# A change to a kernel

A Trainium2 kernel in Tile for eight cores. Each change is traced through the code before it is run; then its result is given, and at the end why.

## The inputs

From the reference program:

~~~python
D_MODEL = 2048
BATCH = 1
SEQ = 512
DEPTH = 1
D_MIX = D_MODEL
D_ATT = D_MIX // 2
D_RNN = D_MIX - D_ATT
N_Q_HEADS = 16
N_KV_GROUPS = 4
HEADS_PER_GROUP = N_Q_HEADS // N_KV_GROUPS
HEAD_DIM = D_ATT // N_Q_HEADS
D_KV = N_KV_GROUPS * HEAD_DIM
CMP_BLOCK = 32
CMP_STRIDE = 16
CMP_HIDDEN = 4 * HEAD_DIM
SEL_BLOCK = 64
SEL_TOP_N = 8
WINDOW = 512
Q_CHUNK = 128
N_BRANCH = 3
RNN_BLOCKS = 8
RNN_BLOCK_DIM = D_RNN // RNN_BLOCKS
CONV_WIDTH = 4
LRU_C = 8.0
D_FF = 4 * D_MODEL
EPS = 1e-6
NEG = -1e30
FORCE_SCORE = 1e9
SPLIT_SIZES = [D_ATT] + [D_KV] * 6 + [N_BRANCH * N_Q_HEADS, D_RNN, D_RNN]
D_IN = sum(SPLIT_SIZES)
SPLIT_POINTS = [int(v) for v in np.cumsum(SPLIT_SIZES)[:-1]]
kernel_name = "hymba_nsa_rglru_sandwich_adaln_block"
_first_inputs = setup_float32
_narrow_inputs = setup_float32
~~~

The reference program's inputs, by name, type and shape, before any split over the cores:

~~~text
x: bfloat16 [1, 512, 2048]
c: bfloat16 [1, 2048]
w_ada: bfloat16 [1, 2048, 12288]
b_ada: bfloat16 [1, 12288]
g_pre_mix: bfloat16 [1, 2048]
g_post_mix: bfloat16 [1, 2048]
g_pre_mlp: bfloat16 [1, 2048]
g_post_mlp: bfloat16 [1, 2048]
w_in: bfloat16 [1, 2048, 4656]
cmp_w1_k: bfloat16 [1, 2048, 256]
cmp_w2_k: bfloat16 [1, 256, 64]
cmp_pe_k: bfloat16 [1, 32, 64]
cmp_w1_v: bfloat16 [1, 2048, 256]
cmp_w2_v: bfloat16 [1, 256, 64]
cmp_pe_v: bfloat16 [1, 32, 64]
conv_w: bfloat16 [1, 4, 1024]
conv_b: bfloat16 [1, 1024]
w_rg_a: bfloat16 [1, 8, 128, 128]
b_rg_a: bfloat16 [1, 1024]
w_rg_x: bfloat16 [1, 8, 128, 128]
b_rg_x: bfloat16 [1, 1024]
lru_lambda: bfloat16 [1, 1024]
g_grp_att: bfloat16 [1, 1024]
g_grp_rnn: bfloat16 [1, 1024]
w_out: bfloat16 [1, 2048, 2048]
w_ff1: bfloat16 [1, 2048, 8192]
w_ff2: bfloat16 [1, 8192, 2048]
~~~

## The kernel

This version passes the check below.

~~~python
from concourse import mybir, bass
bf = mybir.dt.bfloat16
f32 = mybir.dt.float32
f32r = mybir.dt.float32r
ALU = mybir.AluOpType
AF = mybir.ActivationFunctionType
AX = mybir.AxisListType
G8 = [list(range(8))]
EPS = 1e-6
NEG = -1e30
def input_shard_spec():
    return {
        "w_ff1": (None, None, ("core_a", "core_b", "hbm")),
        "w_ff2": (None, ("core_a", "core_b", "hbm"), None),
    }
def kernel(tc, ins, outs):
    nc = tc.nc
    pid = nc.partition_id()
    V, A, PL, PE = nc.vector, nc.scalar, nc.gpsimd, nc.tensor
    loads, small = [], []
    later = lambda o, i: small.append((o, i))
    def load(out, in_, throttle=True):
        inst = nc.sync.dma_start(out=out, in_=in_)
        if throttle:
            if len(loads) >= 4:
                tc.add_manual_dep(
                    inst.ins, loads[-4].ins.name,
                    mybir.DependencyInfo(mybir.DependencyClass.Sync, mybir.DependencyReason.DATA),
                    reason="load window")
            loads.append(inst)
        if small and len(loads) > 12:
            nc.sync.dma_start(out=small[0][0], in_=small[0][1])
            small.pop(0)
        return inst
    with tc.sbuf_pool(name="sb", bufs=1) as sb, tc.sbuf_pool(name="wk", bufs=2) as wk, \
            tc.psum_pool(name="acc", bufs=3) as acc, tc.psum_pool(name="psm", bufs=3) as psm, \
            tc.psum_pool(name="pst", bufs=2) as pst:
        def c8(shape, name, dt=bf):
            return wk.tile(shape, dt, name=name, tag="c8", bufs=5)
        def x16(shape, dt, name, t):
            return wk.tile(shape, dt, name=name, tag="x16" + t, bufs=2)
        def kt2(shape, name, dt=bf):
            return wk.tile(shape, dt, name=name, tag="k2", bufs=6)
        def kt1(name):
            return wk.tile([128, 512], bf, name=name, tag="P", bufs=9)
        sload = lambda o, i: nc.sync.dma_start(out=o, in_=i)
        aload = lambda o, i: nc.scalar.dma_start(out=o, in_=i)
        def load_k(t, src, parts):
            n = 16 // parts
            for b in range(parts):
                load(t[:, b * n:(b + 1) * n], src[:, b * n:(b + 1) * n])
        craw = sb.tile([128, 16], bf, name="craw")
        sload(craw[:], ins["c"][0].rearrange("(p k) -> p k", k=16))
        wada = ins["w_ada"][0].rearrange("(p k) n -> p k n", k=16)
        def load_ada(a):
            t = c8([128, 16, 256], "ada")
            load_k(t, wada[:, :, bass.ds(pid * 256 + a * 2048, 256)], 4)
            return t
        ada = {1: load_ada(1)}
        para = sb.tile([128, 128], bf, name="para")
        bada = ins["b_ada"][0].rearrange("(a n) -> a n", a=6)
        cols = lambda nm: ins[nm][0].rearrange("(k p) -> k p", p=128)
        aload(para[0:6, :], bada[:, bass.ds(pid * 256, 128)])
        aload(para[6:12, :], bada[:, bass.ds(pid * 256 + 128, 128)])
        aload(para[12:28, :], cols("g_pre_mix"))
        parb = sb.tile([128, 128], bf, name="parb")
        for n, nm in enumerate(["g_post_mix", "g_pre_mlp", "g_post_mlp"]):
            later(parb[16 * n:16 * n + 16, :], cols(nm))
        later(parb[48:52, :], ins["conv_w"][0][:, bass.ds(pid * 128, 128)])
        for n, nm in enumerate(["conv_b", "b_rg_a", "b_rg_x", "lru_lambda", "g_grp_att", "g_grp_rnn"]):
            later(parb[52 + n:53 + n, :], ins[nm][:, bass.ds(pid * 128, 128)])
        later(parb[58:74, :], ins["cmp_pe_k"][0].rearrange("(a b) d -> a (b d)", b=2))
        later(parb[74:90, :], ins["cmp_pe_v"][0].rearrange("(a b) d -> a (b d)", b=2))
        xnat = x16([128, 4, 2048], bf, "xnat", "c")
        for i in range(4):
            for h in range(2):
                load(xnat[:, i, h * 1024:(h + 1) * 1024], ins["x"][0][i * 128:(i + 1) * 128, h * 1024:(h + 1) * 1024])
        win = ins["w_in"][0].rearrange("(k p) n -> p k n", p=128)
        wkv = c8([128, 16, 256], "wkv")
        load_k(wkv, win[:, :, bass.ds(pid * 256 + 1024, 256)], 4)
        ada[0] = load_ada(0)
        wxy = c8([128, 2, 16, 128], "wxy")
        load_k(wxy[:, 0], win[:, :, bass.ds(pid * 128 + 2608, 128)], 4)
        wq = wk.tile([128, 16, 128], bf, name="wq", tag="c4", bufs=2)
        load_k(wq, win[:, :, bass.ds(pid * 128, 128)], 4)
        wrg = sb.tile([128, 2, 128], bf, name="wrg")
        sload(wrg[:, 0, :], ins["w_rg_a"][0][bass.ds(pid, 1), :, :].rearrange("o a b -> (o a) b"))
        sload(wrg[:, 1, :], ins["w_rg_x"][0][bass.ds(pid, 1), :, :].rearrange("o a b -> (o a) b"))
        load_k(wxy[:, 1], win[:, :, bass.ds(pid * 128 + 3632, 128)], 4)
        wg = sb.tile([128, 16, 6], bf, name="wg")
        sload(wg[:], win[:, :, bass.ds(pid * 6 + 2560, 6)])
        Wq32 = c8([128, 16, 128], "wq32", f32r)
        ident = sb.tile([128, 128], bf, name="ident")
        PL.memset(ident[:], 0.0)
        PL.affine_select(out=ident[:], in_=ident[:], compare_op=ALU.not_equal, fill=1.0, base=0,
                         pattern=[[-1, 128]], channel_multiplier=1)
        cmask = sb.tile([128, 128], bf, name="cmask")
        cmaskc = sb.tile([128, 4, 32], bf, name="cmaskc")
        rv = sb.tile([128, 1], f32, name="rv")
        ones = sb.tile([128, 128], bf, name="ones")
        V.memset(ones[:], 1.0)
        J = sb.tile([128, 128], f32, name="J")
        onesf = sb.tile([128, 128], f32, name="onesf")
        V.memset(onesf[:], 1.0)
        gsel = sb.tile([128, 6], f32r, name="gsel")
        mhalf = sb.tile([128, 8], f32, name="mhalf")
        V.memset(mhalf[:], -0.5)
        def late_consts():
            PL.memset(cmask[:], 0.0)
            PL.affine_select(out=cmask[:], in_=cmask[:], compare_op=ALU.is_ge, fill=NEG, base=0,
                             pattern=[[-1, 128]], channel_multiplier=1)
            PL.memset(cmaskc[:], 0.0)
            PL.affine_select(out=cmaskc[:], in_=cmaskc[:], compare_op=ALU.is_ge, fill=NEG, base=-31,
                             pattern=[[128, 4], [-16, 32]], channel_multiplier=1)
            PL.memset(rv[:], 1.0)
            PL.affine_select(out=rv[:], in_=rv[:], compare_op=ALU.is_ge, fill=0.0, base=-31,
                             pattern=[[0, 1]], channel_multiplier=1)
            PL.memset(J[:], 0.0)
            for base in range(-112, 128, 16):
                PL.affine_select(out=J[:], in_=J[:], compare_op=ALU.not_equal, fill=1.0, base=base,
                                 pattern=[[-1, 128]], channel_multiplier=1)
            PL.memset(gsel[:].bitcast(f32), 0.0)
            for base in range(0, 128, 32):
                PL.affine_select(out=gsel[:].bitcast(f32), in_=gsel[:].bitcast(f32), compare_op=ALU.not_equal, fill=1.0, base=-base,
                                 pattern=[[-1, 6]], channel_multiplier=1)
        order = tc.manual_schedule(engines={mybir.EngineType.PE, mybir.EngineType.Activation, mybir.EngineType.DVE, mybir.EngineType.Pool})
        order.__enter__()
        cth = sb.tile([128, 16], f32, name="cth")
        A.activation(cth[:], craw[:], AF.Tanh, scale=0.5)
        cact = sb.tile([128, 16], bf, name="cact")
        V.scalar_tensor_tensor(cact[:], cth[:], 1.0, craw[:], ALU.add, ALU.mult)
        xT = [x16([128, 8, 512], f32r, f"xT{h}", "a") for h in range(2)]
        sq4 = sb.tile([128, 4], f32, name="sq4")
        junk = wk.tile([128, 2048], bf, name="junk", tag="c4", bufs=2)
        def xtile(i):
            for h in range(2):
                tp = acc.tile([128, 8, 128], bf, name="tpx", tag="acc") if h else psm.tile([128, 8, 128], bf, name="tpx", tag="S")
                for m in range(8):
                    PE.transpose(tp[:, m, :], xnat[:, i, (h * 8 + m) * 128:(h * 8 + m + 1) * 128], ident[:])
                V.tensor_copy(xT[h][:, 0:5, i * 128:(i + 1) * 128], tp[:, 0:5])
                A.copy(xT[h][:, 5:8, i * 128:(i + 1) * 128], tp[:, 5:8])
        def xk(k):
            return xT[k // 8][:, k % 8, :]
        ppa = pst.tile([128, 128], bf, name="ppa", tag="t")
        PE.transpose(ppa[:, 0:28], para[0:28, :], ident[0:28, 0:28])
        pca = sb.tile([128, 28], f32, name="pca")
        V.tensor_copy(pca[:], ppa[:, 0:28])
        gpm = pca[:, 12:28]
        def modvec(a, out):
            ps = pst.tile([128, 2], f32, name="psada", tag="t")
            for b in range(2):
                for k in range(16):
                    PE.matmul(ps[:, b:b + 1], ada[a][:, k, b * 128:(b + 1) * 128], cact[:, k:k + 1],
                              start=k == 0, stop=k == 15)
            V.scalar_tensor_tensor(out, ps[:], 0.5, pca[:, a:a + 7:6], ALU.mult, ALU.add)
        Wkv32 = x16([128, 16, 256], f32r, "wkv32", "c")
        Wr32 = x16([128, 2, 16, 128], f32r, "wr32", "b")
        kvr = x16([64, 8, 512], f32r, "kvr", "b")
        wg32 = sb.tile([128, 16, 32], f32r, name="wg32")
        PL.memset(wg32[:].bitcast(f32), 0.0)
        mine1 = sb.tile([128, 2], f32, name="mine1")
        mine0 = sb.tile([128, 2], f32, name="mine0")
        sc1 = sb.tile([128, 8, 2], f32, name="sc1")
        sh1 = sb.tile([128, 8, 2], f32, name="sh1")
        a1 = sb.tile([128, 16], f32, name="a1")
        shl = sb.tile([128, 16, 2], bf, name="shl")
        rs4 = sb.tile([128, 4], f32, name="rs4")
        rsb = kt2([128, 512], "rsb", f32)
        bias = sb.tile([128, 6], f32, name="bias")
        V.memset(bias[:, 5:6], 0.0)
        def proj(w, cn=128):
            ps = acc.tile([128, 512], f32, name="pacc", tag="acc")
            for k in range(16):
                PE.matmul(ps[0:cn, :], w(k), xk(k), start=k == 0, stop=k == 15)
            return ps
        def biasvec(w, j, cn=128):
            pb = pst.tile([128, 2], f32, name="pb", tag="t")
            for k in range(16):
                PE.matmul(pb[0:cn, :], w(k), shl[:, k, :], start=k == 0, stop=k == 15)
            V.tensor_reduce(bias[0:cn, j:j + 1], pb[0:cn, :], axis=AX.X, op=ALU.add)
        def rowscaled(ps, cn=128):
            t = kt2([128, 512], "tq", f32)
            V.tensor_tensor(t[0:cn, :], ps[0:cn, :], rsb[0:cn, :], ALU.mult)
            return t
        def wscale(dst, src, both=True):
            for k in range(16):
                if both and k % 8 in (1, 4, 6):
                    A.activation(dst[:, k, :], src[:, k, :], AF.Copy, scale=a1[:, k:k + 1])
                else:
                    V.tensor_scalar(dst[:, k, :], src[:, k, :], a1[:, k:k + 1], None, ALU.mult)
        modvec(1, mine1[:])
        with tc.collective(replica_groups=G8, shared_outs=[sc1[:], sh1[:], kvr[:]], sems=3) as cc:
            inc = cc.remote_dma_broadcast_einops(sc1[:], mine1[:], remote_sem=cc.sems[0], repeat="R p f -> S p R f")
            late_consts()
            cc.wait_inc(cc.sems[0], inc, acquire=[sc1[:]])
            for i in range(3):
                xtile(i)
            V.scalar_tensor_tensor(a1[:], sc1[:].rearrange("p r f -> p (r f)"), 1.0, gpm, ALU.add, ALU.mult)
            xtile(3)
            wscale(Wkv32, wkv, False)
            for i in range(4):
                A.activation(junk[:], xnat[:, i, :], AF.Square, accum_out=sq4[:, i:i + 1])
            ps0 = proj(lambda k: Wkv32[:, k, 0:128])
            modvec(0, mine0[:])
            inc = cc.remote_dma_broadcast_einops(sh1[:], mine0[:], remote_sem=cc.sems[1], repeat="R p f -> S p R f")
            V.tensor_scalar(rs4[:], sq4[:], 1.0 / 2048, EPS, ALU.mult, ALU.add)
            PL.tensor_tensor(rs4[:], rs4[:], mhalf[:, 0:4], ALU.pow)
            cc.wait_inc(cc.sems[1], inc, acquire=[sh1[:]])
            ps1 = proj(lambda k: Wkv32[:, k, 128:256])
            shf = sh1[:].rearrange("p r f -> p (r f)")
            V.tensor_copy(shl[:, :, 0], shf)
            V.tensor_tensor(shl[:, :, 1], shf, shl[:, :, 0], ALU.subtract)
            dgf = kt2([128, 512], "dgf", f32)
            for i in range(4):
                V.tensor_scalar(dgf[:, i * 128:(i + 1) * 128], ident[:], rs4[:, i:i + 1], None, ALU.mult)
            wscale(Wr32[:, 0], wxy[:, 0])
            pR = psm.tile([128, 512], f32, name="S", tag="S")
            for i in range(4):
                PE.matmul(pR[:, i * 128:(i + 1) * 128], onesf[:], dgf[:, i * 128:(i + 1) * 128], start=True, stop=True)
            for half_ in range(2):
                biasvec(lambda k: wkv[:, k, half_ * 128:half_ * 128 + 128], half_)
            V.tensor_copy(rsb[:], pR[:])
            t0 = rowscaled(ps0)
            t1 = rowscaled(ps1)
            kvs = x16([64, 8, 512], f32r, "kvs", "c")
            for half, t in ((0, t0), (1, t1)):
                for g in range(2):
                    s = (half * 2 + g) * 2
                    rows = slice(g * 64, g * 64 + 64)
                    A.activation(kvs[:, s, :], t[rows, :], AF.Identity, bias=bias[rows, half:half + 1])
                    V.tensor_scalar(kvs[:, s + 1, :], t[rows, :], bias[rows, half:half + 1], None, ALU.add)
            inc = cc.remote_dma_broadcast_einops(kvr[:], kvs[:], remote_sem=cc.sems[2], rearrange="R p S f -> S p R f")
            cc.wait_inc(cc.sems[2], inc, acquire=[kvr[:]])
        w1c, w2c = [], []
        for nm in "kv":
            t = c8([128, 16, 256], "w1" + nm)
            load_k(t, ins["cmp_w1_" + nm][0].rearrange("(k p) n -> p k n", p=128), 4)
            w1c.append(t)
            t = sb.tile([128, 2, 64], bf, name="w2" + nm)
            sload(t[:], ins["cmp_w2_" + nm][0].rearrange("(k p) n -> p k n", p=128))
            w2c.append(t)
        ada[2] = load_ada(2)
        xs = sb.tile([128, 2, 512], bf, name="xs")
        xrows = ins["x"][0].rearrange("(i r) c -> r i c", i=4)
        for n in range(8):
            sload(xs[n * 16:n * 16 + 16].rearrange("p h (i c) -> p (h i) c", i=2),
                  xrows[bass.ds(pid * 16, 16), :, n * 256:(n + 1) * 256])
        wscale(Wq32, wq)
        psx = proj(lambda k: Wr32[:, 0, k, :])
        biasvec(lambda k: wxy[:, 0, k, :], 2)
        xp = sb.tile([128, 516], bf, name="xp")
        V.memset(xp[:, 0:4], 0.0)
        t = rowscaled(psx)
        A.activation(xp[:, 4:516], t[:], AF.Identity, bias=bias[:, 2:3])
        ppb = pst.tile([128, 128], bf, name="ppb", tag="t")
        PE.transpose(ppb[:, 0:90], parb[0:90, :], ident[0:90, 0:90])
        pc = sb.tile([128, 90], f32, name="pc")
        V.tensor_copy(pc[:], ppb[:, 0:90])
        gpo, gpl, gpp = (pc[:, 16 * n:16 * n + 16] for n in range(3))
        convw, convb = pc[:, 48:52], pc[:, 52:53]
        lam, gatt, grnn = pc[:, 55:56], pc[:, 56:57], pc[:, 57:58]
        V.tensor_tensor(wg32[:, :, 0:6], wg[:], a1[:].unsqueeze(2).to_broadcast([128, 16, 6]), ALU.mult)
        pebf = sb.tile([128, 32], bf, name="pebf")
        V.tensor_copy(pebf[:], ppb[:, 58:90])
        cdiag = sb.tile([128, 4, 128], bf, name="cdiag")
        for k in range(4):
            V.tensor_scalar(cdiag[:, k, :], ident[:], convw[:, k:k + 1], None, ALU.mult)
        lt = sb.tile([128, 8], f32, name="lt")
        V.tensor_scalar(lt[:, 0:1], lam, -1.0, None, ALU.mult)
        V.tensor_tensor(lt[:, 1:2], lam, lt[:, 0:1], ALU.max)
        A.activation(lt[:, 2:3], lt[:, 1:2], AF.Exp, scale=-1.0)
        A.activation(lt[:, 3:4], lt[:, 2:3], AF.Ln, bias=1.0)
        psq = proj(lambda k: Wq32[:, k, :])
        wscale(Wr32[:, 1], wxy[:, 1])
        V.tensor_scalar(lt[:, 4:5], lt[:, 2:3], 1.0, -1.0, ALU.add, ALU.add)
        V.tensor_scalar(lt[:, 5:6], lt[:, 4:5], 0.0, None, ALU.is_equal)
        V.tensor_tensor(lt[:, 3:4], lt[:, 3:4], lt[:, 5:6], ALU.add)
        V.tensor_tensor(lt[:, 4:5], lt[:, 4:5], lt[:, 5:6], ALU.add)
        V.reciprocal(lt[:, 4:5], lt[:, 4:5])
        V.tensor_tensor(lt[:, 3:4], lt[:, 3:4], lt[:, 4:5], ALU.mult)
        V.tensor_tensor(lt[:, 3:4], lt[:, 3:4], lt[:, 2:3], ALU.mult)
        sp4 = sb.tile([128, 4], f32, name="sp4")
        V.tensor_scalar(lt[:, 6:7], lt[:, 0:1], 0.0, None, ALU.max)
        V.tensor_tensor(lt[:, 6:7], lt[:, 6:7], lt[:, 3:4], ALU.add)
        V.tensor_scalar(sp4[:, 0:1], lt[:, 6:7], 4.0, None, ALU.mult)
        V.tensor_scalar(sp4[:, 1:2], lt[:, 6:7], -4.0, None, ALU.mult)
        V.tensor_scalar(sp4[:, 2:3], lt[:, 6:7], -8.0, None, ALU.mult)
        hb = sb.tile([128, 2], f32, name="hb")
        V.tensor_scalar(hb[:], pc[:, 53:55], 0.5, None, ALU.mult)
        psc = acc.tile([128, 512], f32, name="psc", tag="acc")
        for k in range(4):
            PE.matmul(psc[:], cdiag[:, k, :], xp[:, 1 + k:513 + k], start=k == 0, stop=k == 3)
        xc = kt1("xc")
        V.tensor_scalar(xc[:], psc[:], convb, None, ALU.add)
        KC, VC, KS, VS, KW, VW = range(6)
        kvb = sb.tile([128, 2, 512], bf, name="kvb")
        vsb = sb.tile([64, 2, 512], bf, name="vsb")
        for n, b in enumerate((KC, VC)):
            V.tensor_copy(kvb[0:64, n, :], kvr[:, b, :])
            A.copy(kvb[64:128, n, 0:511], kvr[:, b, 1:512])
        biasvec(lambda k: wq[:, k, :], 4)
        qT = sb.tile([64, 2, 512], f32r, name="qT")
        t = rowscaled(psq)
        for h in range(2):
            V.tensor_scalar(qT[:, h, :], t[h * 64:h * 64 + 64, :], bias[h * 64:h * 64 + 64, 4:5], 0.125, ALU.add, ALU.mult)
        for n, b in enumerate((VS, VW)):
            A.copy(vsb[:, n, :], kvr[:, b, :])
        psg = acc.tile([128, 512], f32, name="pacc", tag="acc")
        def gates(ks):
            for k in ks:
                g = k % 4
                PE.matmul(psg[g * 32:g * 32 + 32, :], wg32[:, k, :], xk(k), start=k < 4, stop=k >= 12,
                          tile_position=(0, g * 32))
        gates(range(10))
        rtb = x16([128, 4096], f32, "rt", "c")
        rt = rtb[:, 0:2560].rearrange("p (a b) -> p a b", a=5)
        tr = []
        for b in range(2):
            ps = acc.tile([128, 512], f32, name="psr", tag="acc")
            PE.matmul(ps[:], wrg[:, b, :], xc[:], start=True, stop=True)
            t = rt[:, b, :]
            A.activation(t, ps[:], AF.Tanh, scale=0.5, bias=hb[:, b:b + 1])
            tr.append(t)
        gates(range(10, 16))
        biasvec(lambda k: wg[:, k, :], 5, 6)
        lth, la, le = rt[:, 2, :], rt[:, 3, :], rt[:, 4, :]
        A.activation(lth, tr[0], AF.Tanh, scale=sp4[:, 0:1], bias=sp4[:, 0:1])
        A.activation(la, tr[0], AF.Exp, scale=sp4[:, 1:2], bias=sp4[:, 1:2])
        A.activation(le, tr[0], AF.Exp, scale=sp4[:, 2:3], bias=sp4[:, 2:3])
        V.scalar_tensor_tensor(le, le, 1.0, lth, ALU.add, ALU.mult)
        A.activation(le, le, AF.Sqrt, scale=0.25)
        V.scalar_tensor_tensor(tr[1], tr[1], 1.0, xc[:], ALU.add, ALU.mult)
        gl = kt2([128, 512], "gl", f32r)
        V.tensor_tensor(gl[:], psg[:], rsb[:], ALU.mult)
        V.tensor_scalar(gl[:], gl[:], bias[:, 5:6], None, ALU.add)
        psy = proj(lambda k: Wr32[:, 1, k, :])
        biasvec(lambda k: wxy[:, 1, k, :], 3)
        ada[4] = load_ada(4)
        ada[3] = load_ada(3)
        mods = sb.tile([128, 8], f32, name="mods")
        MODS = (2, 4, 3, 5)
        def mod(n):
            modvec(MODS[n], mods[:, 2 * n:2 * n + 2])
        ona = sb.tile([128, 4, 128], bf, name="ona")
        ssq = [sb.tile([128, 4], f32, name=f"ssq{H}") for H in range(2)]
        junk = kt2([128, 1024], "junk")
        Pc = [sb.tile([128, 128], bf, name=f"Pc{h}") for h in range(4)]
        for h in range(4):
            PL.memset(Pc[h][:], 0.0)
        nm = sb.tile([128, 4, 6], f32, name="nm")
        sm = sb.tile([128, 4, 6], f32, name="sm")
        gt = sb.tile([128, 4, 6], f32, name="gt")
        UA = [(i, h, br) for i in range(4) for h, br in ((0, 1), (0, 2), (1, 1), (1, 2), (0, 0), (1, 0))]
        UB = [(i, h, br) for i in range(4) for h in range(2) for br in (1, 2, 0)]
        S_, P_, dg_, pt_, ptb_, pso_ = {}, {}, {}, {}, {}, {}
        def st_score(u):
            i, h, br = u
            N = (i + 1) * 128
            S = psm.tile([128, 512], f32, name="S", tag="S")
            kk = kvr[:, (KS, KW)[br - 1], 0:N] if br else kc[:]
            PE.matmul(S[:, 0:N if br else 32], qT[:, h, i * 128:i * 128 + 128], kk, start=True, stop=False)
            if br:
                PE.matmul(S[:, N - 128:N], ident[:], cmask[:], start=False, stop=True)
            else:
                PE.matmul(S[:, 0:31], ident[:], cmaskc[:, i, 0:31], start=False, stop=True)
            S_[u] = S
        def st_max(u):
            i, h, br = u
            n, idx = (i + 1) * 128 if br else 31, h * 3 + br
            V.reduce_max(nm[:, i, idx:idx + 1], S_[u][:, 0:n], axis=AX.X, negate=True)
        def st_exp(u):
            i, h, br = u
            n, idx = (i + 1) * 128 if br else 31, h * 3 + br
            p = kt1("P") if br else Pc[h * 2 + i % 2]
            A.activation(p[:, 0:n], S_[u][:, 0:n], AF.Exp, bias=nm[:, i, idx:idx + 1], accum_out=sm[:, i, idx:idx + 1])
            P_[u] = p
        def st_weights(i):
            V.reciprocal(sm[:, i, :], sm[:, i, :])
            V.tensor_tensor(sm[:, i, :], sm[:, i, :], gt[:, i, :], ALU.mult)
            for u in UB[6 * i:6 * i + 6]:
                _, h, br = u
                dg = wk.tile([128, 128], bf, name="dg", tag="dg", bufs=6)
                (V if i == 3 and br == 1 and h == 0 else PL).tensor_scalar(dg[:], ident[:], sm[:, i, h * 3 + br:h * 3 + br + 1], None, ALU.mult)
                dg_[u] = dg
        def st_pt(u):
            i, h, br = u
            pt = acc.tile([128, 512], f32, name="PT", tag="acc")
            for j in range(i + 1 if br else 1):
                PE.matmul(pt[:, j * 128:j * 128 + 128], P_[u][:, j * 128:j * 128 + 128], dg_[u][:], start=True, stop=True)
            pt_[u] = pt
        def st_copy(u):
            i, h, br = u
            n = (i + 1) * 128 if br else 128
            ptb = wk.tile([128, 512], bf, name="ptb", tag="ptb", bufs=4)
            if br == 1:
                V.tensor_copy(ptb[:, 0:n], pt_[u][:, 0:n])
            else:
                A.copy(ptb[:, 0:n], pt_[u][:, 0:n])
            ptb_[u] = ptb
        def st_pv(u):
            i, h, br = u
            nb = i + 1 if br else 1
            if h == 0 and br == 1:
                pso_[i] = pst.tile([128, 128], f32, name="pso", tag="t")
            for j in range(nb):
                vv = vn[:, br - 1, j, :] if br else vc[:]
                PE.matmul(pso_[i][:, h * 64:h * 64 + 64], ptb_[u][:, j * 128:j * 128 + 128], vv,
                          start=br == 1 and j == 0, stop=br == 0 and j == nb - 1)
            if h == 1 and br == 0:
                V.tensor_copy(ona[:, i, :], pso_[i][:])
                A.activation(junk[:, 0:128], pso_[i][:], AF.Square, accum_out=ssq[i // 2][:, i % 2:i % 2 + 1])
        LAG = 9
        def step(t):
            at = lambda L, n: L[n] if 0 <= n < 24 else None
            b = t - LAG
            for f, L, n in ((st_score, UA, t + 1), (st_pt, UB, b), (st_max, UA, t), (st_exp, UA, t - 1),
                            (st_copy, UB, b - 1), (st_pv, UB, b - 2)):
                u = at(L, n)
                if u is not None:
                    f(u)
            if t >= 8 and (t - 8) % 6 == 0 and (t - 8) // 6 < 4:
                st_weights((t - 8) // 6)
        step(-1)
        step(0)
        pg = pst.tile([128, 4, 6], f32, name="pg", tag="t")
        for i in range(4):
            PE.matmul(pg[:, i, :], gl[:, i * 128:(i + 1) * 128], gsel[:], start=True, stop=True)
        A.activation(gt[:], pg[:], AF.Tanh, scale=0.5)
        V.tensor_scalar(gt[:], gt[:], 0.5, 0.5, ALU.mult, ALU.add)
        for h in range(2):
            V.tensor_scalar(gt[:, 0, 3 * h:3 * h + 1], gt[:, 0, 3 * h:3 * h + 1], rv[:], None, ALU.mult)
        def gelu_in(t, y):
            V.tensor_tensor(t, y, y, ALU.mult)
            V.tensor_scalar(t, t, 0.044715, 1.0, ALU.mult, ALU.add)
            V.tensor_tensor(t, t, y, ALU.mult)
        def gelu_out(out, t, y):
            A.activation(t, t, AF.Tanh, scale=0.7978845608028654)
            V.scalar_tensor_tensor(out, t, 1.0, y, ALU.add, ALU.mult)
        PL.tensor_tensor(le, le, tr[1], ALU.mult)
        yb = kt1("yb")
        t = rowscaled(psy)
        A.activation(yb[:], t[:], AF.Identity, bias=bias[:, 3:4])
        step(1)
        psh = pst.tile([128, 2, 2, 32], f32, name="psh", tag="t")
        psb = pst.tile([128, 4], f32, name="psb", tag="t")
        hid = sb.tile([128, 2, 2, 32], bf, name="hid")
        PL.memset(hid[:], 0.0)
        for n, b in enumerate((KC, VC)):
            for hf in range(2):
                for jj in range(16):
                    PE.matmul(psh[:, n, hf, 0:31], w1c[n][:, jj, hf * 128:(hf + 1) * 128],
                              kvb[:, n, 2 * jj:2 * jj + 481:16], start=jj == 0, stop=jj == 15)
        ge = kt1("ge")
        gelu_in(ge[:], yb[:])
        A.activation(ge[:], ge[:], AF.Tanh, scale=0.7978845608028654)
        hr = tr[0]
        V.tensor_tensor_scan(hr, la, le, 0.0, ALU.mult, ALU.add)
        step(2)
        for n in range(2):
            for hf in range(2):
                for jj in range(16):
                    PE.matmul(psb[:, 2 * n + hf:2 * n + hf + 1], w1c[n][:, jj, hf * 128:(hf + 1) * 128],
                              pebf[:, n * 16 + jj:n * 16 + jj + 1], start=jj == 0, stop=jj == 15)
        bpe = sb.tile([128, 4], f32, name="bpe")
        V.tensor_copy(bpe[:], psb[:])
        V.tensor_tensor(hid[:, :, :, 0:31], psh[:, :, :, 0:31],
                        bpe[:].rearrange("p (a b) -> p a b", a=2).unsqueeze(3).to_broadcast([128, 2, 2, 31]), ALU.add)
        gh = sb.tile([128, 2, 2, 32], bf, name="gh")
        ghf, hidf = (t[:].rearrange("p a b c -> p (a b c)") for t in (gh, hid))
        geh = sb.tile([128, 128], bf, name="geh")
        gelu_in(geh[:], hidf)
        gelu_out(ghf, geh[:], hidf)
        pv = pst.tile([128, 2, 4, 64], bf, name="pv", tag="t")
        for n in range(2):
            for j in range(4):
                PE.transpose(pv[:, n, j, :], vsb[:, n, j * 128:(j + 1) * 128], ident[0:64, 0:64])
        vn = sb.tile([128, 2, 4, 64], bf, name="vn")
        kc = sb.tile([64, 32], f32r, name="kc")
        vc = sb.tile([128, 64], bf, name="vc")
        PL.memset(vc[:], 0.0)
        mod(0)
        mod(1)
        psk = pst.tile([128, 96], f32, name="psk", tag="t")
        for hf in range(2):
            PE.matmul(psk[0:64, 0:32], w2c[0][:, hf, :], gh[:, 0, hf, :], start=hf == 0, stop=hf == 1)
        for hf in range(2):
            PE.matmul(psk[0:32, 32:96], gh[:, 1, hf, :], w2c[1][:, hf, :], start=hf == 0, stop=hf == 1)
        V.tensor_copy(vn[:], pv[:])
        V.tensor_scalar(kc[:], psk[0:64, 0:32], 0.5, None, ALU.mult)
        V.tensor_scalar(vc[0:32, :], psk[0:32, 32:96], 0.5, None, ALU.mult)
        step(3)
        V.scalar_tensor_tensor(ge[:], ge[:], 1.0, yb[:], ALU.add, ALU.mult)
        orn = sb.tile([128, 512], bf, name="orn")
        V.scalar_tensor_tensor(orn[:], ge[:], 0.5, hr, ALU.mult, ALU.mult)
        osq = sb.tile([128, 512], bf, name="osq")
        PL.tensor_tensor(osq[:], orn[:], orn[:], ALU.mult)
        step(4)
        wo = c8([128, 2, 2048], "wo")
        for b in range(4):
            load(wo[:, b // 2, b % 2 * 1024:b % 2 * 1024 + 1024],
                 ins["w_out"][0][bass.ds(pid * 128 + b // 2 * 1024, 128), b % 2 * 1024:b % 2 * 1024 + 1024])
        ada[5] = load_ada(5)
        w1 = [x16([128, 8, 1024], bf, f"w1{h}", "a") for h in range(2)]
        w1v = ins["w_ff1"][0].rearrange("(k p) n -> p k n", p=128)
        for k in range(16):
            load(w1[k // 8][:, k % 8, :], w1v[:, k, :])
        step(5)
        mod(2)
        step(6)
        step(7)
        step(8)
        step(9)
        step(10)
        step(11)
        step(12)
        step(13)
        mod(3)
        for t in range(14, 17):
            step(t)
        modr = sb.tile([128, 8, 8], f32, name="modr")
        with tc.collective(replica_groups=G8, shared_outs=[modr[:]], sems=1) as cc:
            inc = cc.remote_dma_broadcast_einops(modr[:], mods[:], remote_sem=cc.sems[0], repeat="R p f -> S p R f")
            cc.wait_inc(cc.sems[0], inc, acquire=[modr[:]])
        psr = pst.tile([128, 4], f32, name="psrn", tag="t")
        for i in range(4):
            PE.matmul(psr[:, i:i + 1], osq[:, i * 128:(i + 1) * 128], ones[:, 0:1], start=True, stop=True)
        for H in range(2):
            V.tensor_copy(ssq[H][:, 2:4], psr[:, 2 * H:2 * H + 2])
        for t in range(17, 20):
            step(t)
        gt1, sc2, sh2, gt2 = (modr[:, :, 2 * n:2 * n + 2] for n in range(4))
        def rowvec(col, name):
            L = kt2([128, 2, 128], "L")
            V.tensor_copy(L[:].rearrange("p m (n u) -> p m n u", n=8),
                          col.rearrange("p (n m) -> p m n", n=8).unsqueeze(3).to_broadcast([128, 2, 8, 16]))
            out = sb.tile([128, 256], bf, name=name)
            ps = acc.tile([128, 512], f32, name="pacc", tag="acc")
            for m in range(2):
                PE.matmul(ps[:, m * 128:(m + 1) * 128], L[:, m, :], ident[:], start=True, stop=True)
            V.tensor_copy(out[:], ps[:, 0:256])
            return out
        v16 = lambda t: t.rearrange("p (r f) -> p r f", f=2)
        g1c = sb.tile([128, 16], f32, name="g1c")
        V.tensor_tensor(v16(g1c[:]), gt1, v16(gpo), ALU.mult)
        a2 = sb.tile([128, 16], f32, name="a2")
        V.scalar_tensor_tensor(v16(a2[:]), sc2, 1.0, v16(gpl), ALU.add, ALU.mult)
        sh2c = sb.tile([128, 16], f32, name="sh2c")
        V.tensor_copy(v16(sh2c[:]), sh2)
        g2c = sb.tile([128, 16], f32, name="g2c")
        V.tensor_tensor(v16(g2c[:]), gt2, v16(gpp), ALU.mult)
        step(20)
        G1 = rowvec(g1c[:], "G1")
        step(21)
        w2v = ins["w_ff2"][0].rearrange("(k p) n -> p k n", p=128)
        w2 = [x16([128, 4, 2048], bf, f"w2{h}", "b") for h in range(2)]
        for k in range(16):
            load(w2[k // 8][:, k // 2 % 4, k % 2 * 1024:k % 2 * 1024 + 1024], w2v[:, k // 2, k % 2 * 1024:k % 2 * 1024 + 1024])
        oT = sb.tile([128, 2, 512], bf, name="oT")
        AG = "R p f -> S p R f"
        def gnorm_a(H):
            rg = sb.tile([128, 4], f32, name=f"rg{H}")
            V.tensor_reduce(rg[:], ssqa[H][:].rearrange("p r f -> p f r"), axis=AX.X, op=ALU.add)
            V.tensor_scalar(rg[:], rg[:], 1.0 / 1024, EPS, ALU.mult, ALU.add)
            PL.tensor_tensor(rg[:], rg[:], mhalf[:, 0:4], ALU.pow)
            return rg
        def gnorm_b(H, rg):
            gnorm_dg(H, rg)
            gnorm_o(H)
        po_ = {}
        def gnorm_dg(H, rg):
            po_[H] = po = acc.tile([128, 2, 256], f32, name="po", tag="acc")
            for b in range(2):
                for i2 in range(2):
                    dg = wk.tile([128, 128], bf, name="dg", tag="dg", bufs=6)
                    V.tensor_scalar(dg[:], ident[:], rg[:, b * 2 + i2:b * 2 + i2 + 1], None, ALU.mult)
                    PE.matmul(po[:, b, i2 * 128:(i2 + 1) * 128], ones[:] if b else ona[:, 2 * H + i2, :], dg[:],
                              start=True, stop=True)
        def gnorm_o(H):
            po = po_[H]
            cols = slice(H * 256, H * 256 + 256)
            A.activation(oT[:, 0, cols], po[:, 0, :], AF.Copy, scale=gatt)
            V.scalar_tensor_tensor(oT[:, 1, cols], orn[:, cols], grnn, po[:, 1, :], ALU.mult, ALU.mult)
        snd_ = {}
        def evict(i, n, psums, both=False):
            if n == 0:
                snd_[i] = wk.tile([128, 4, 512], bf, name="snd", tag="c4", bufs=2)
            ps = psums(n, i)
            if both:
                V.tensor_copy(snd_[i][:, n, 0:256], ps[:, 0:256])
                A.copy(snd_[i][:, n, 256:512], ps[:, 256:512])
            elif n % 2:
                V.tensor_copy(snd_[i][:, n, :], ps[:])
            else:
                A.copy(snd_[i][:, n, :], ps[:])
        def half(i):
            return slice(i % 2 * 256, i % 2 * 256 + 256)
        def send(cc, sem, i, rcv, n0=0, n1=4):
            return cc.remote_dma_broadcast_einops(rcv[n0 * 32:n1 * 32, :, half(i)],
                                                  snd_[i][:, n0:n1].rearrange("p n (a c) -> p (n a) c", a=2),
                                                  remote_sem=sem, rearrange="R (S u) n c -> S (n u) R c",
                                                  sizes={"S": 8, "u": 16})
        def total(rcv, cols):
            t = acc.tile([128, 512], f32, name="tot", tag="acc")
            n = cols.stop - cols.start
            for r in range(8):
                PE.matmul(t[:, 0:n], ident[:], rcv[:, r, cols], start=r == 0, stop=r == 7)
            return t
        def mixps(n, i):
            ps = acc.tile([128, 512], f32, name="pacc", tag="acc") if n % 2 else psm.tile([128, 512], f32, name="S", tag="S")
            for b in range(2):
                PE.matmul(ps[:], oT[:, b, i * 128:(i + 1) * 128], wo[:, b, n * 512:(n + 1) * 512], start=b == 0, stop=b == 1)
            return ps
        def rms_scale(sq, name, rows=slice(0, 128)):
            pj = pst.tile([128, 1], f32, name="pj", tag="t")
            PE.matmul(pj[:], J[rows, :], sq[rows, :], start=True, stop=True)
            rs = sb.tile([128, 1], f32, name="rs" + name)
            V.tensor_scalar(rs[rows, :], pj[rows, :], 1.0 / 2048, EPS, ALU.mult, ALU.add)
            PL.tensor_tensor(rs[rows, :], rs[rows, :], mhalf[rows, 0:1], ALU.pow)
            return rs
        def rms_sq(src, name, nb):
            sq = sb.tile([128, nb], f32, name="sq" + name)
            for j in range(nb):
                A.activation(kt2([128, 512], "junk")[:, 0:256], src[:, j * 256:j * 256 + 256], AF.Square,
                             accum_out=sq[:, j:j + 1])
            return sq
        def rms_scale(sq, name, nb):
            pj = pst.tile([128, nb], f32, name="pj", tag="t")
            PE.matmul(pj[:], J[:], sq[:], start=True, stop=True)
            rs = sb.tile([128, nb], f32, name="rs" + name)
            V.tensor_scalar(rs[:], pj[:], 1.0 / 2048, EPS, ALU.mult, ALU.add)
            PL.tensor_tensor(rs[:], rs[:], mhalf[:, 0:nb], ALU.pow)
            return rs
        def post_end(tot, G, res, out, rs, nb):
            tm = kt2([128, 512], "tm", f32)
            for j in range(nb):
                c = slice(j * 256, j * 256 + 256)
                V.scalar_tensor_tensor(tm[:, c], tot[:, c], rs[:, j:j + 1], G[:], ALU.mult, ALU.mult)
            V.tensor_tensor(out, tm[:, 0:nb * 256], res, ALU.add)
        def chain_x(H):
            tot = total(rcvm[H], slice(0, 512))
            sq = rms_sq(tot, f"m{H}", 2)
            yield None
            rs = rms_scale(sq, f"pm{H}", 2)
            post_end(tot, G1, xs[:, H, :], x1[:, H, :], rs, 2)
            sq = rms_sq(x1[:, H, :], f"y{H}", 2)
            yield None
            rs = rms_scale(sq, f"y{H}", 2)
            yield None
            xn = kt2([128, 512], "xn")
            for j in range(2):
                c = slice(j * 256, j * 256 + 256)
                V.tensor_scalar(xn[:, c], x1[:, H, c], rs[:, j:j + 1], None, ALU.mult)
            yield None
            tp = pst.tile([128, 4, 128], bf, name="tp", tag="t")
            for j in range(4):
                m, i2 = j // 2, j % 2
                PE.transpose(tp[:, j, :], xn[:, i2 * 256 + m * 128:i2 * 256 + m * 128 + 128], ident[:])
            xt = kt2([128, 512], "xt")
            V.tensor_copy(xt[:], tp[:].rearrange("p a b -> p (a b)"))
            yield xt
        def allgather_h2(cc, sems, h2T, xt):
            return [cc.remote_dma_broadcast_einops(h2T[:, :, p * 256:p * 256 + 256], xt[:, p * 256:p * 256 + 256],
                                                   remote_sem=sems[p], repeat=AG) for p in range(2)]
        def wait_h2(cc, sems, inc, h2T, p):
            cc.wait_inc(sems[p], inc[p], acquire=[h2T[:, :, p * 256:p * 256 + 256]])
        KORD = [n * 2 + m for m in range(2) for n in range(8)]
        def modulate(h2T, h2, p):
            src = h2T.rearrange("p R (m i n u) -> p R m i n u", m=2, i=2, n=8)
            for j, k in enumerate(KORD[8 * p:8 * p + 8]):
                n, m = k // 2, k % 2
                o = h2[:, k, :].rearrange("p (R i u) -> p R i u", R=8, i=2)
                if j % 3 == 1:
                    A.activation(o, src[:, :, m, :, n, :], AF.Identity, scale=a2[:, k:k + 1], bias=sh2c[:, k:k + 1])
                else:
                    V.tensor_scalar(o, src[:, :, m, :, n, :], a2[:, k:k + 1], sh2c[:, k:k + 1], ALU.mult, ALU.add)
        def ff1(H, h2, fs=range(8)):
            for f in fs:
                ps = acc.tile([128, 512], f32, name="pacc", tag="acc") if f % 2 else psm.tile([128, 512], f32, name="S", tag="S")
                for j, k in enumerate(KORD):
                    PE.matmul(ps[:, 0:256], w1[k // 8][:, k % 8, f * 128:(f + 1) * 128], h2[:, k, :], start=j == 0, stop=j == 15)
                r = wk.tile([128, 256], bf, name="relu", tag="relu")
                A.activation(r[:], ps[:, 0:256], AF.Relu)
                rp = r[:].rearrange("p (R i u) -> p i R u", R=8, i=2)
                V.tensor_tensor(aT[:, f, 2 * H:2 * H + 2], rp, rp, ALU.mult)
        def ffps(n, i):
            ps = acc.tile([128, 512], f32, name="pacc", tag="acc")
            for f in range(8):
                PE.matmul(ps[:], aT[:, f, i].rearrange("p R u -> p (R u)"), w2[f // 4][:, f % 4, n * 512:(n + 1) * 512],
                          start=f == 0, stop=f == 7)
            return ps
        x1 = sb.tile([128, 2, 512], f32, name="x1")
        big = rtb[:].bitcast(bf)
        h2Ta = big[:, 0:4096].rearrange("p (R f) -> p R f", R=8)
        h2a = big[:, 4096:8192].rearrange("p (k t) -> p k t", k=16)
        rcvm = [c8([128, 8, 512], f"rcvm{H}") for H in range(2)]
        ssqa = [sb.tile([128, 8, 4], f32, name=f"ssqa{H}") for H in range(2)]
        with tc.collective(replica_groups=G8, shared_outs=[ssqa[0][:], ssqa[1][:], rcvm[0][:], rcvm[1][:], h2Ta], sems=9) as cc:
            sm_ = cc.sems
            def wait_rows(sem, inc, t, i2):
                cc.wait_inc(sem, inc, acquire=[t[:, :, half(i2)]])
            step(22)
            inc = cc.remote_dma_broadcast_einops(ssqa[0][:], ssq[0][:], remote_sem=sm_[0], repeat=AG)
            cc.wait_inc(sm_[0], inc, acquire=[ssqa[0][:]])
            step(23)
            step(24)
            rg0 = gnorm_a(0)
            step(25)
            gnorm_b(0, rg0)
            ia = []
            for i in range(2):
                for n in range(4):
                    if n == 3 and i == 1:
                        ip = send(cc, sm_[8], 1, rcvm[0], 0, 3)
                    evict(i, n, mixps)
                ia.append(send(cc, sm_[2 + i], i, rcvm[0], 3 * i))
                step(26 + i)
            for t in range(28, 24 + LAG + 2):
                step(t)
            inc = cc.remote_dma_broadcast_einops(ssqa[1][:], ssq[1][:], remote_sem=sm_[1], repeat=AG)
            cc.wait_inc(sm_[8], ip, acquire=[rcvm[0][0:96, :, half(1)]])
            wait_rows(sm_[2], ia[0], rcvm[0], 0)
            cc.wait_inc(sm_[3], ia[1], acquire=[rcvm[0][96:128, :, half(1)]])
            chain = chain_x(0)
            next(chain)
            next(chain)
            cc.wait_inc(sm_[1], inc, acquire=[ssqa[1][:]])
            rg1 = gnorm_a(1)
            next(chain)
            gnorm_dg(1, rg1)
            next(chain)
            xt = next(chain)
            gnorm_o(1)
            ih = allgather_h2(cc, sm_[6:8], h2Ta, xt)
            for n in range(4):
                evict(2, n, mixps)
            ib = [send(cc, sm_[4], 2, rcvm[1])]
            wait_h2(cc, sm_[6:8], ih, h2Ta, 0)
            modulate(h2Ta, h2a, 0)
            for n in range(4):
                evict(3, n, mixps)
            wait_h2(cc, sm_[6:8], ih, h2Ta, 1)
            ib.append(send(cc, sm_[5], 3, rcvm[1]))
            modulate(h2Ta, h2a, 1)
            for i in range(2):
                wait_rows(sm_[4 + i], ib[i], rcvm[1], i)
            aT = c8([128, 8, 4, 8, 16], "aT")
            ff1(0, h2a, range(0, 2))
            chain = chain_x(1)
            xt = None
            next(chain)
            ff1(0, h2a, range(2, 3))
            next(chain)
            ff1(0, h2a, range(3, 5))
            next(chain)
            next(chain)
            ff1(0, h2a, range(5, 6))
            xt = next(chain)
            G2 = rowvec(g2c[:], "G2")
            ff1(0, h2a, range(6, 7))
        big = x16([128, 2, 4096], bf, "h2b", "c")
        h2Tb = big[:, 0, :].rearrange("p (R f) -> p R f", R=8)
        h2b = big[:, 1, :].rearrange("p (k t) -> p k t", k=16)
        rcvf = [c8([128, 8, 512], f"rcvf{H}") for H in range(2)]
        fin = [c8([128, 2, 8, 256], f"fin{H}") for H in range(2)]
        with tc.collective(replica_groups=G8, shared_outs=[h2Tb, rcvf[0][:], rcvf[1][:], fin[0][:], fin[1][:]], sems=11) as cc:
            sm_ = cc.sems
            ih = allgather_h2(cc, sm_[8:10], h2Tb, xt)
            wait_h2(cc, sm_[8:10], ih, h2Tb, 0)
            modulate(h2Tb, h2b, 0)
            ff1(0, h2a, range(7, 8))
            wait_h2(cc, sm_[8:10], ih, h2Tb, 1)
            modulate(h2Tb, h2b, 1)
            ff1(1, h2b)
            inf = {}
            ft = {}
            def finish_a(i):
                H = i // 2
                if i == 3:
                    cc.wait_inc(sm_[10], ifp[0], acquire=[rcvf[1][0:96, :, half(3)]])
                    cc.wait_inc(sm_[3], ifs[3], acquire=[rcvf[1][96:128, :, half(3)]])
                else:
                    cc.wait_inc(sm_[i], ifs[i], acquire=[rcvf[H][:, :, half(i)]])
                tot = total(rcvf[H], half(i))
                ft[i] = tot, rms_sq(tot, f"f{i}", 1)
            def finish_b(i):
                H = i // 2
                tot, sq = ft[i]
                rs = rms_scale(sq, f"f{i}", 1)
                yo = kt2([128, 256], "yo")
                post_end(tot, G2, x1[:, H, half(i)], yo[:], rs, 1)
                return yo
            def finish_c(i, yo):
                H = i // 2
                inf[i] = cc.remote_dma_broadcast_einops(fin[H][:, i % 2], yo[:], remote_sem=sm_[4 + i],
                                                        repeat="R (n u) c -> S (R u) n c", sizes={"n": 8, "u": 16})
            def store(i):
                H = i // 2
                cc.wait_inc(sm_[4 + i], inf[i], acquire=[fin[H][:, i % 2]])
                nc.sync.dma_start(out=outs[0][0][i * 128:(i + 1) * 128, :],
                                  in_=fin[H][:, i % 2].rearrange("p n c -> p (n c)"))
            ifs, ifp = {}, []
            for i in range(4):
                for n in range(2):
                    evict(i, n, ffps)
                if i:
                    finish_a(i - 1)
                evict(i, 2, ffps)
                if i == 3:
                    ifp.append(send(cc, sm_[10], 3, rcvf[1], 0, 3))
                if i:
                    yo = finish_b(i - 1)
                if 0 < i < 3:
                    finish_c(i - 1, yo)
                evict(i, 3, ffps, i == 3)
                ifs[i] = send(cc, sm_[i], i, rcvf[i // 2], 3 if i == 3 else 0)
                if i == 3:
                    finish_c(2, yo)
                if i:
                    store(i - 1)
            finish_a(3)
            finish_c(3, finish_b(3))
            store(3)
        order.__exit__(None, None, None)
~~~

## The check

Each version is built for the chip and then run in the instruction-level simulator with its race detector on. The run must end, and the outputs must be finite and agree with the reference within bounds. A version can fail by a data race, a semaphore race, a deadlock, NaN or inf, wrong values, a read of memory that it has not written, or a refusal by the build. The simulator fills memory that was never written with NaN and refuses most reads of bytes that still belong to an earlier tile. Tile gives a tile its slot at its first write; tiles of one tag take their slots in the order in which the code first writes them, while other ready work may be reordered; a deadlock over slots is found when the kernel is built.

## Change 1, to the kernel above

~~~diff
--- before.py
+++ after.py
@@ -156,8 +156,8 @@
         Wkv32 = x16([128, 16, 256], f32r, "wkv32", "c")
         Wr32 = x16([128, 2, 16, 128], f32r, "wr32", "b")
         kvr = x16([64, 8, 512], f32r, "kvr", "b")
-        wg32 = sb.tile([128, 16, 32], f32r, name="wg32")
-        PL.memset(wg32[:].bitcast(f32), 0.0)
+        wgf = sb.tile([128, 16, 6], f32, name="wgf")
+        wgs = sb.tile([128, 16, 12], bf, name="wgs")
         mine1 = sb.tile([128, 2], f32, name="mine1")
         mine0 = sb.tile([128, 2], f32, name="mine0")
         sc1 = sb.tile([128, 8, 2], f32, name="sc1")
@@ -259,7 +259,9 @@
         gpo, gpl, gpp = (pc[:, 16 * n:16 * n + 16] for n in range(3))
         convw, convb = pc[:, 48:52], pc[:, 52:53]
         lam, gatt, grnn = pc[:, 55:56], pc[:, 56:57], pc[:, 57:58]
-        V.tensor_tensor(wg32[:, :, 0:6], wg[:], a1[:].unsqueeze(2).to_broadcast([128, 16, 6]), ALU.mult)
+        V.tensor_tensor(wgf[:], wg[:], a1[:].unsqueeze(2).to_broadcast([128, 16, 6]), ALU.mult)
+        V.tensor_copy(wgs[:, :, 0:6], wgf[:])
+        V.tensor_tensor(wgs[:, :, 6:12], wgf[:], wgs[:, :, 0:6], ALU.subtract)
         pebf = sb.tile([128, 32], bf, name="pebf")
         V.tensor_copy(pebf[:], ppb[:, 58:90])
         cdiag = sb.tile([128, 4, 128], bf, name="cdiag")
@@ -305,13 +307,11 @@
             V.tensor_scalar(qT[:, h, :], t[h * 64:h * 64 + 64, :], bias[h * 64:h * 64 + 64, 4:5], 0.125, ALU.add, ALU.mult)
         for n, b in enumerate((VS, VW)):
             A.copy(vsb[:, n, :], kvr[:, b, :])
-        psg = acc.tile([128, 512], f32, name="pacc", tag="acc")
-        def gates(ks):
+        psy = acc.tile([128, 512], f32, name="pacc", tag="acc")
+        def yproj(ks):
             for k in ks:
-                g = k % 4
-                PE.matmul(psg[g * 32:g * 32 + 32, :], wg32[:, k, :], xk(k), start=k < 4, stop=k >= 12,
-                          tile_position=(0, g * 32))
-        gates(range(10))
+                PE.matmul(psy[:], Wr32[:, 1, k, :], xk(k), start=k == 0, stop=k == 15)
+        yproj(range(8))
         rtb = x16([128, 4096], f32, "rt", "c")
         rt = rtb[:, 0:2560].rearrange("p (a b) -> p a b", a=5)
         tr = []
@@ -321,8 +321,7 @@
             t = rt[:, b, :]
             A.activation(t, ps[:], AF.Tanh, scale=0.5, bias=hb[:, b:b + 1])
             tr.append(t)
-        gates(range(10, 16))
-        biasvec(lambda k: wg[:, k, :], 5, 6)
+        yproj(range(8, 16))
         lth, la, le = rt[:, 2, :], rt[:, 3, :], rt[:, 4, :]
         A.activation(lth, tr[0], AF.Tanh, scale=sp4[:, 0:1], bias=sp4[:, 0:1])
         A.activation(la, tr[0], AF.Exp, scale=sp4[:, 1:2], bias=sp4[:, 1:2])
@@ -330,10 +329,6 @@
         V.scalar_tensor_tensor(le, le, 1.0, lth, ALU.add, ALU.mult)
         A.activation(le, le, AF.Sqrt, scale=0.25)
         V.scalar_tensor_tensor(tr[1], tr[1], 1.0, xc[:], ALU.add, ALU.mult)
-        gl = kt2([128, 512], "gl", f32r)
-        V.tensor_tensor(gl[:], psg[:], rsb[:], ALU.mult)
-        V.tensor_scalar(gl[:], gl[:], bias[:, 5:6], None, ALU.add)
-        psy = proj(lambda k: Wr32[:, 1, k, :])
         biasvec(lambda k: wxy[:, 1, k, :], 3)
         ada[4] = load_ada(4)
         ada[3] = load_ada(3)
@@ -420,12 +415,31 @@
                     f(u)
             if t >= 8 and (t - 8) % 6 == 0 and (t - 8) // 6 < 4:
                 st_weights((t - 8) // 6)
-        step(-1)
-        step(0)
-        pg = pst.tile([128, 4, 6], f32, name="pg", tag="t")
+        psh = pst.tile([128, 2, 2, 32], f32, name="psh", tag="t")
+        psb = pst.tile([128, 4], f32, name="psb", tag="t")
+        hid = sb.tile([128, 2, 2, 32], bf, name="hid")
+        PL.memset(hid[:], 0.0)
+        for n, b in enumerate((KC, VC)):
+            for hf in range(2):
+                for jj in range(16):
+                    PE.matmul(psh[:, n, hf, 0:31], w1c[n][:, jj, hf * 128:(hf + 1) * 128],
+                              kvb[:, n, 2 * jj:2 * jj + 481:16], start=jj == 0, stop=jj == 15)
+        pg = pst.tile([128, 5, 12], f32, name="pg", tag="t")
         for i in range(4):
-            PE.matmul(pg[:, i, :], gl[:, i * 128:(i + 1) * 128], gsel[:], start=True, stop=True)
-        A.activation(gt[:], pg[:], AF.Tanh, scale=0.5)
+            for k in range(16):
+                xb = xT[k // 8][:, k % 8, :].bitcast(bf).rearrange("p (t two) -> p t two", two=2)
+                PE.matmul(pg[:, i, :], xb[:, i * 128:(i + 1) * 128, 1], wgs[:, k, :], start=k == 0, stop=k == 15)
+        for k in range(16):
+            for j in range(2):
+                PE.matmul(pg[:, 4, 0:6], shl[:, k, j:j + 1].to_broadcast([128, 128]), wg[:, k, :],
+                          start=k == 0 and j == 0, stop=k == 15 and j == 1)
+        gl = sb.tile([128, 5, 12], f32, name="gl")
+        V.tensor_copy(gl[:, 0:4], pg[:, 0:4])
+        V.tensor_copy(gl[:, 4, 0:6], pg[:, 4, 0:6])
+        V.tensor_tensor(gt[:], gl[:, 0:4, 0:6], gl[:, 0:4, 6:12], ALU.add)
+        for i in range(4):
+            V.scalar_tensor_tensor(gt[:, i, :], gt[:, i, :], rs4[:, i:i + 1], gl[:, 4, 0:6], ALU.mult, ALU.add)
+        A.activation(gt[:], gt[:], AF.Tanh, scale=0.5)
         V.tensor_scalar(gt[:], gt[:], 0.5, 0.5, ALU.mult, ALU.add)
         for h in range(2):
             V.tensor_scalar(gt[:, 0, 3 * h:3 * h + 1], gt[:, 0, 3 * h:3 * h + 1], rv[:], None, ALU.mult)
@@ -436,26 +450,6 @@
         def gelu_out(out, t, y):
             A.activation(t, t, AF.Tanh, scale=0.7978845608028654)
             V.scalar_tensor_tensor(out, t, 1.0, y, ALU.add, ALU.mult)
-        PL.tensor_tensor(le, le, tr[1], ALU.mult)
-        yb = kt1("yb")
-        t = rowscaled(psy)
-        A.activation(yb[:], t[:], AF.Identity, bias=bias[:, 3:4])
-        step(1)
-        psh = pst.tile([128, 2, 2, 32], f32, name="psh", tag="t")
-        psb = pst.tile([128, 4], f32, name="psb", tag="t")
-        hid = sb.tile([128, 2, 2, 32], bf, name="hid")
-        PL.memset(hid[:], 0.0)
-        for n, b in enumerate((KC, VC)):
-            for hf in range(2):
-                for jj in range(16):
-                    PE.matmul(psh[:, n, hf, 0:31], w1c[n][:, jj, hf * 128:(hf + 1) * 128],
-                              kvb[:, n, 2 * jj:2 * jj + 481:16], start=jj == 0, stop=jj == 15)
-        ge = kt1("ge")
-        gelu_in(ge[:], yb[:])
-        A.activation(ge[:], ge[:], AF.Tanh, scale=0.7978845608028654)
-        hr = tr[0]
-        V.tensor_tensor_scan(hr, la, le, 0.0, ALU.mult, ALU.add)
-        step(2)
         for n in range(2):
             for hf in range(2):
                 for jj in range(16):
@@ -488,6 +482,19 @@
         V.tensor_copy(vn[:], pv[:])
         V.tensor_scalar(kc[:], psk[0:64, 0:32], 0.5, None, ALU.mult)
         V.tensor_scalar(vc[0:32, :], psk[0:32, 32:96], 0.5, None, ALU.mult)
+        PL.tensor_tensor(le, le, tr[1], ALU.mult)
+        step(-1)
+        step(0)
+        step(1)
+        yb = kt1("yb")
+        t = rowscaled(psy)
+        A.activation(yb[:], t[:], AF.Identity, bias=bias[:, 3:4])
+        step(2)
+        ge = kt1("ge")
+        gelu_in(ge[:], yb[:])
+        A.activation(ge[:], ge[:], AF.Tanh, scale=0.7978845608028654)
+        hr = tr[0]
+        V.tensor_tensor_scan(hr, la, le, 0.0, ALU.mult, ALU.add)
         step(3)
         V.scalar_tensor_tensor(ge[:], ge[:], 1.0, yb[:], ALU.add, ALU.mult)
         orn = sb.tile([128, 512], bf, name="orn")
~~~

### Trace

1. Hunks in order.
 - `wg32` (f32r, 16x32) and its Pool memset go. `wgf` (f32, 16x6) and `wgs` (bf16, 16x12) come in pool `sb`.
 - The gate-weight product now writes `wgf`; its bf16 high part goes to `wgs[:, :, 0:6]` and the remainder to `6:12`.
 - `psg` and `gates` go. `psy` (tag `acc`, 3 slots) is filled by `yproj(range(8))` and `yproj(range(8, 16))`, on both sides of the two `psr` matmuls.
 - `biasvec(..., 5, 6)`, the old `gl` (tag `k2`) and `psy = proj(...)` go.
 - `psh`, `psb`, `hid` and the `psh` matmuls move ahead of `pg`. `pg` becomes [128,5,12] in tag `t` (2 slots), with new matmuls, a new `gl` in `sb` and new `gt` arithmetic.
 - The `le` product, `step(-1)` to `step(2)`, `yb`, the `ge` start and the scan move behind `kc` and `vc`.

2. `wgf`/`wgs`: who writes before the first read? `V.tensor_tensor(wgf[:], wg[:], a1...)` covers all 96 columns per partition. The copy writes `wgs[:, :, 0:6]`, and the subtract reads that and writes `6:12`. All 12 columns are written before PE reads them, and the cross-engine waits come from Tile. The remainder is the same f32-minus-bf16 form that `shl[:, :, 1]` uses, so it leaves about 16 mantissa bits. Space: 2048 bytes leave; 384 + 384 + 240 arrive, so `sb` shrinks.

3. `psy` in `acc`: can three slots jam? In the code ahead of `yproj(range(8))`, `psc` is read into `xc` and `psq` by `rowscaled(psq)`, both on DVE. `psy` holds one slot and the two `psr` tiles take the others, each drained by a Tanh. The next `acc` writer is `st_pt`, which needs b = t - 9 >= 0, thus step 9. `rowscaled(psy)` comes after step 1. No jam.

4. Does an open accumulation survive the `psr` matmuls between? k=0 starts, k=7 ends the first part, k=8 resumes with start false, k=15 stops. The Trainium skill's PSUM page says a starting matmul clears written-bits only in its own bank and quadrants, and tiles take a bank each. The sum survives. `Wr32[:, 1]` was filled by the `wscale` beside `psq`, earlier.

5. `xb`: is index 1 the right half? `xT[..][:, k % 8, :]` is [128,512] of 4-byte words; as bf16 it is [128,1024], and rearranged it is [128,512,2]. In little-endian order element 1 is the upper half, the bf16 prefix. `xT` was copied from bf16 transposes, so the low half is zero and the view is exact. For i=0 the columns are tokens 0..127, i=2 gives 256..383, i=3 gives 384..511. Stationary [128,128] with step 2 and moving [128,12] are both bf16; output is [128 tokens,12]. The step lies inside the range that the skill's TensorE page gives for fast weight load.

6. The bias group: `shl[:, k, j:j+1].to_broadcast([128, 128])` is a stationary operand of step 0, moving `wg[:, k, :]`, output `pg[:, 4, 0:6]`. Every output row receives the sum over k and j of shl times wg: the same high-plus-low total that `biasvec` reduced. Start is true only at k=0, j=0, and stop only at k=15, j=1. Step 0 also falls in the quoted step range.

7. Do five groups in one bank disturb each other? They run one after another: group 0 finishes k=15 before group 1 clears the bits. Cleared bits leave data alone, so earlier results stay. `pg` is 240 bytes, one bank. The unwritten `pg[:, 4, 6:12]` is skipped: the copies take `pg[:, 0:4]` and `pg[:, 4, 0:6]`, and `gl[:, 4, 6:12]` is never read.

8. Are the values equal to the old ones? Old: psg * rsb + bias, transposed through `gsel`. New: partition p of row i is token 128i+p, and `rs4[:, i:i+1]` comes from the Square of `xnat[:, i, :]`, the same token. `gt = (hi + lo) * rs4 + bias`, then Tanh with scale 0.5. The columns keep `wg`'s six. It agrees. `bias[:, 5]` and `gsel` are now written and unread, which breaks no read.

9. Tag `t`, two slots: first writes run `psh`, `pg`, `psb`, `pv`. `psh` is released only by the `hid` add, which needs `bpe` from `psb`. Does `psb` wait for `psh`? With strict rotation it would, and that would be a cycle. Is rotation the rule? In the old code `pv` is followed by `psada` for mod(0), `psada` for mod(1) and `psk`, all before `V.tensor_copy(vn[:], pv[:])` on the ordered DVE. Rotation would give mod(1) the slot of `pv`, whose release lies behind mod(1)'s own read, so that version would hang. It passes, so any freed slot serves. `psb` takes the slot of `pg`, freed by the two `gl` copies; these precede `bpe` on DVE and need only `pg`. No cycle.

10. After that: `pv` takes a slot once `bpe` or `hid` is done, and the `psada` pair and `psk` cycle through the other. This is the old sequence.

11. Moved steps: `step(3)` scores UA[4], br 0, which reads `kc`, already written. `psm`: -1, 0 and 1 score units 0, 1, 2, with max and exp following as before; step 2's score of unit 3 reuses unit 0's slot, whose exp was in step 1. Tag `P`, 9 slots: after `xc` come P0, `yb`, P1, `ge`, P2. By step 8 six P tiles are alive and `yb` and `ge` are freed by the `orn` code. Room remains.

12. `le`, `tr`: Pool's product reads `le` after its Sqrt and `tr[1]` after its DVE update; the scan into `tr[0]` follows all three activations reading it. `hr` is read after step 3. `st_weights(0)` at t=8 reads `gt`, long since written. No unordered pair, since Tile tracks each of these tiles.

13. `xT` lives until the `pg` matmuls; `w1` (tag `x16a`) loads later in the code and waits for that release, while nothing `pg` needs is loaded behind `w1`. `rsb` in `k2` is last read by `rowscaled(psy)`, and `k2` has one tenant fewer. `w1c` is needed by `psh` and `psb`, both ahead of `wo`.

14. Weighing: no fault stands. The riskiest new access is the allocation of `psb` while `psh` is held, closed by the `pv`/`psada`/`psk` sequence, which already needs a free-slot choice. Next is the strided bf16 view of `xT`, closed by the bf16 source of `xT`. The forecast is a pass, with a small remainder for a build refusal of the step-0 or step-2 stationary operands.

Verdict before the run: it passes the check (chance of passing: 87 in 100).

### Result

The version passed the check.

## Why change 1 passed

A near version read memory that it had not written, or went out of bounds:

~~~text
concourse.bass_interp.WorkerFailure: Worker process crashed during simulation: 1 (exit code 1), 2 (exit code 1), 3 (exit code 1), 4 (exit code 1), 5 (exit code 1), 6 (exit code 1), 7 (exit code 1), 8 (exit code 1)
Worker 1 raised RuntimeError: Attempt to read data for psum tensor pg_924 (id: 29) accessed memory that's partially uninitialized
(The other workers' errors are in this exception's `raised`, and on stderr.)
~~~

From that version to this one:

~~~diff
--- before.py
+++ after.py
@@ -435,5 +435,6 @@
                           start=k == 0 and j == 0, stop=k == 15 and j == 1)
         gl = sb.tile([128, 5, 12], f32, name="gl")
-        V.tensor_copy(gl[:], pg[:])
+        V.tensor_copy(gl[:, 0:4], pg[:, 0:4])
+        V.tensor_copy(gl[:, 4, 0:6], pg[:, 4, 0:6])
         V.tensor_tensor(gt[:], gl[:, 0:4, 0:6], gl[:, 0:4, 6:12], ALU.add)
         for i in range(4):
~~~

The easiest place to break was the last row of `pg`. The tile is `[128, 5, 12]`, but the bias group writes only `pg[:, 4, 0:6]`, so `pg[:, 4, 6:12]` gets no matmul at all. Rows 0 to 3 are written in full, because `wgs[:, k, :]` has 12 columns and both halves are filled before PE reads them.

The passing version evacuates exactly what was written: `V.tensor_copy(gl[:, 0:4], pg[:, 0:4])` and `V.tensor_copy(gl[:, 4, 0:6], pg[:, 4, 0:6])`. The later readers keep to the same bytes: `gl[:, 0:4, 0:6]`, `gl[:, 0:4, 6:12]` and `gl[:, 4, 0:6]`.

The near version differs only in `V.tensor_copy(gl[:], pg[:])`, which also reads those six columns. Its message names psum tensor `pg_924` as "partially uninitialized", which fits that single read. The deciding rule, that a read of never-written PSUM is refused, comes from the stated check and that message.

The other risk is `psb` being written while `psh` still holds one of the two `t` slots. `pg` is released by the two copies into `gl`, which need only `pg`, so no cycle forms.

The trace in hindsight. The forecast was right. Step 7 decided it: it names `pg[:, 4, 6:12]` as unwritten and shows that both copies skip it, which is the near version's fault. The final step nevertheless ranks `psb`'s slot as the riskiest access and leaves this one out.

The recounts hold: 16x32x4 = 2048 bytes leave; 16x6x4 = 384, 16x12x2 = 384 and 5x12x4 = 240 arrive.

Step 9 inferred free-slot choice from `pv`, two `psada` and `psk` in a version known to pass. The pass fits that and shows no slot cycle. It also settles, for build and simulator, the step-0 `shl` and step-2 `xb` stationary operands that the last step left open; on a chip they are not run.

To carry over. When a PSUM tile is widened so that several matmul groups of different width share it, compare the columns each group writes with the columns the evacuating copy reads, and check that later readers stay within them.
